# Depthwise-convolution stage of the conformer mixer: gated activations moved from PSUM to SBUF, DVE tap sums moved into PSUM, scratch slots and tap shares reassigned

A Trainium2 kernel in raw Bass, reviewed for correctness before it was run.

## The reference

~~~python
import jax, jax.numpy as jnp
from jax import lax
import numpy as np
D_MODEL = 2048
BATCH = 1
SEQ = 256
DEPTH = 2
CHUNK = 64
N_MIXERS = 2
N_LAYERS_A = (DEPTH + 1) // 2
N_LAYERS_B = DEPTH // 2
CONV_A_WIDTH = 31
CONV_B_WIDTH = 3
D_FF = 4 * D_MODEL
PLE_DIM = 256
EPS = 1e-6
kernel_name = "hybrid_conformer_shortconv_trunk"
def rmsnorm(x, g):
    xf = x.astype(jnp.float32)
    r = lax.rsqrt(jnp.mean(xf * xf, axis=-1, keepdims=True) + EPS)
    return (xf * r).astype(x.dtype) * g
def causal_depthwise_conv(x, w):
    k_width, channels = w.shape
    return lax.conv_general_dilated(
        x, w[:, None, :],
        window_strides=(1,),
        padding=[(k_width - 1, 0)],
        dimension_numbers=("NWC", "WIO", "NWC"),
        feature_group_count=channels)
def conformer_conv_module(u, w_pw1, b_pw1, w_dw, b_dw, g_norm, w_pw2, b_pw2):
    a = jnp.einsum("bsd,de->bse", u, w_pw1) + b_pw1
    val, gate = jnp.split(a, 2, axis=-1)
    v = val * jax.nn.sigmoid(gate)
    v = causal_depthwise_conv(v, w_dw) + b_dw
    v = rmsnorm(v, g_norm)
    v = jax.nn.silu(v)
    return jnp.einsum("bsd,de->bse", v, w_pw2) + b_pw2
def short_gated_conv(u, w_in, w_conv, w_out):
    bcv = jnp.einsum("bsd,de->bse", u, w_in)
    gate_b, gate_c, v = jnp.split(bcv, 3, axis=-1)
    y = gate_b * causal_depthwise_conv(gate_c * v, w_conv)
    return jnp.einsum("bsd,de->bse", y, w_out)
def squared_relu_mlp(u, w1, w2):
    hdn = jnp.square(jax.nn.relu(jnp.einsum("bsd,df->bsf", u, w1)))
    return jnp.einsum("bsf,fd->bsd", hdn, w2)
def per_layer_embedding(h, p_i, g_norm, w_proj, w_gate):
    e = jnp.einsum("bsk,kd->bsd", p_i, w_proj)
    g = jax.nn.sigmoid(jnp.einsum("bsd,de->bse", rmsnorm(h, g_norm), w_gate))
    return g * e
def setup_inputs(seed: int = 0) -> dict:
    key = jax.random.key(seed)
    ks = jax.random.split(key, 24)
    def nrm(k, shape, scale):
        return jax.random.normal(k, shape, jnp.float32) * scale
    def gain(k, shape):
        return 1.0 + 0.05 * jax.random.normal(k, shape, jnp.float32)
    D = D_MODEL
    return {
        "x": nrm(ks[0], (BATCH, SEQ, D), 1.0),
        "p": nrm(ks[1], (DEPTH, BATCH, SEQ, PLE_DIM), 1.0),
        "norm_mix": gain(ks[2], (DEPTH, D)),
        "norm_mlp": gain(ks[3], (DEPTH, D)),
        "norm_ple": gain(ks[4], (DEPTH, D)),
        "cf_w_pw1": nrm(ks[5], (N_LAYERS_A, D, 2 * D), D ** -0.5),
        "cf_b_pw1": nrm(ks[6], (N_LAYERS_A, 2 * D), 0.02),
        "cf_w_dw": nrm(ks[7], (N_LAYERS_A, CONV_A_WIDTH, D), CONV_A_WIDTH ** -0.5),
        "cf_b_dw": nrm(ks[8], (N_LAYERS_A, D), 0.02),
        "cf_norm": gain(ks[9], (N_LAYERS_A, D)),
        "cf_w_pw2": nrm(ks[10], (N_LAYERS_A, D, D), D ** -0.5),
        "cf_b_pw2": nrm(ks[11], (N_LAYERS_A, D), 0.02),
        "sc_w_in": nrm(ks[12], (N_LAYERS_B, D, 3 * D), D ** -0.5),
        "sc_w_conv": nrm(ks[13], (N_LAYERS_B, CONV_B_WIDTH, D), CONV_B_WIDTH ** -0.5),
        "sc_w_out": nrm(ks[14], (N_LAYERS_B, D, D), D ** -0.5),
        "mlp_w1": nrm(ks[15], (DEPTH, D, D_FF), D ** -0.5),
        "mlp_w2": nrm(ks[16], (DEPTH, D_FF, D), D_FF ** -0.5),
        "ple_w_proj": nrm(ks[17], (DEPTH, PLE_DIM, D), PLE_DIM ** -0.5),
        "ple_w_gate": nrm(ks[18], (DEPTH, D, D), D ** -0.5),
        "norm_final": gain(ks[19], (D,)),
    }
def reference(x, p, norm_mix, norm_mlp, norm_ple,
              cf_w_pw1, cf_b_pw1, cf_w_dw, cf_b_dw, cf_norm, cf_w_pw2, cf_b_pw2,
              sc_w_in, sc_w_conv, sc_w_out,
              mlp_w1, mlp_w2, ple_w_proj, ple_w_gate, norm_final):
    h = x
    for i in range(DEPTH):
        j = i // N_MIXERS
        u = rmsnorm(h, norm_mix[i])
        if i % N_MIXERS == 0:
            m = conformer_conv_module(u, cf_w_pw1[j], cf_b_pw1[j], cf_w_dw[j], cf_b_dw[j],
                                      cf_norm[j], cf_w_pw2[j], cf_b_pw2[j])
        else:
            m = short_gated_conv(u, sc_w_in[j], sc_w_conv[j], sc_w_out[j])
        h = h + m
        h = h + squared_relu_mlp(rmsnorm(h, norm_mlp[i]), mlp_w1[i], mlp_w2[i])
        h = h + per_layer_embedding(h, p[i], norm_ple[i], ple_w_proj[i], ple_w_gate[i])
    return rmsnorm(h, norm_final)
_drawn_inputs = setup_inputs
def setup_inputs(seed=0):
    import zlib
    import numpy as np
    out = dict(_drawn_inputs(seed))
    spreads = {}
    factors = {'norm_ple': 6.696, 'cf_b_pw1': 3.682}
    for name, (base, spread) in spreads.items():
        noise = np.random.default_rng([zlib.crc32(name.encode()), seed]).standard_normal(out[name].shape)
        drawn = base * np.exp(spread * noise) if base else spread * noise
        out[name] = __import__('jax').numpy.asarray(drawn.astype(out[name].dtype))
    for name, factor in factors.items():
        out[name] = (out[name] * factor).astype(out[name].dtype)
    return out
~~~

## The kernel before

This version failed with a data race:

~~~text
PsumBankConflict: PSUM bank conflict (core 0): DVE READ(tp) and the earlier Activation READ(tp) both use PSUM bank 6, partitions 0-31, and nothing orders them: the earlier instruction is Activation instruction #31 and engine DVE is only synchronized with Activation instructions through #26. Two engines may not access one 2048-byte PSUM bank within the same 32-partition quadrant at the same time, reads included and whether or not their bytes overlap (here partitions 0-127 on Activation and 0-127 on DVE): the bank is one single-ported RAM per partition and the hardware does not arbitrate. On trn2 the NEFF runs to completion and NRT reports TRAINIUM_NC_ERROR_TYPE_PSUM_COLLISION (NRT_EXEC_COMPLETED_WITH_ERR, code 1004), a colliding read can return corrupted data and a colliding Activation or DVE write is mostly dropped; measured for every pairing of a PE write, an Activation read or write and a DVE read or write in one block, clean across quadrants and across banks. Order the two with a semaphore wait, or put them on different banks. (neuron-cc's scheduler fences such pairs, in a pass concourse does not run; Tile serializes the accesses to each PSUM bank.)
Prior Instruction I-6414 : ACT Activation out=[dt.float32@vpad_set+888:[[1144, 128], [1, 256]]] in=[dt.float32@tp_set+28:[[1024, 128], [1, 256]], 0, dt.float32@vec_rows_set+448:[[720, 128], [16, 1]], 0] func=ActivationFunctionType.Copy  update:S[made_ready]++1
[cut]
~~~

Parts that the change does not touch are left out, as marked.

~~~python
from contextlib import ExitStack
import concourse.bass as bass
from concourse import mybir
F32 = mybir.dt.float32
F32R = mybir.dt.float32r
ALU = mybir.AluOpType
ACT = mybir.ActivationFunctionType
AX = mybir.AxisListType
P = 128
EPS = 1e-6
NB = 512
KC = 16
HALVES = 8
TILES = 4
BLOCKS = 4
SLOTS = 4
FIELDS = ("b", "a", "T", "x", "o", "t", "xh", "s", "hd")
class Place:
    def __init__(self, n):
        self.b, self.a, self.T, self.x, self.o, self.t, self.xh, self.s, self.hd = (n[f] for f in FIELDS)
    def counts(self):
        return dict(zip(FIELDS, (self.b, self.a, self.T, self.x, self.o, self.t, self.xh, self.s, self.hd)))
class Unit(Place):
    def __init__(self, kind, at, per):
        super().__init__(at)
        self.kind, self.per = kind, dict(per)
# ... lines 27 to 35 left out
class Steps:
    def __init__(self, engine, sem):
        self.engine, self.sem, self.n, self.emitted = engine, sem, 0, 0
    def mark(self, instruction):
        instruction.then_inc(self.sem, 1)
        self.n = self.n + 1
        self.emitted += 1
        return self.n
    def wait(self, n=None):
        self.engine.wait_ge(self.sem, self.n if n is None else n)
    def loop(self, i, start, per):
        self.kept = (self.n, self.emitted, start, per)
        if per:
            self.n = self.n + (i - start) * per
    def end(self, stop):
        n, emitted, start, per = self.kept
        assert self.emitted - emitted == per, (self.emitted - emitted, per)
        self.n = n + (stop - start) * per
def trunk(nc, t_in, out):
    x, p = t_in["x"], t_in["p"]
    _, SEQ, D = x.shape
    DEPTH, _, _, PLE = p.shape
    WA = t_in["cf_w_dw"].shape[1]
    WB = t_in["sc_w_conv"].shape[1]
    assert SEQ == 2 * P and D == KC * P == BLOCKS * NB and DEPTH == 2 and PLE == 2 * P
    GROUPS = t_in["mlp_w1"].shape[2] // D
    PAD = WA - 1
    UNITS = 8
    UC = 2 * P
    CHUNKS = 2 * UNITS
    RPG = P // KC
    ROW_DW, ROW_BDW, ROW_CFN = 0, 4 * RPG, 4 * RPG + 1
    ROW_MIX, ROW_MLP, ROW_PLE, ROW_SC = 4 * RPG + 2, 4 * RPG + 4, 4 * RPG + 6, 5 * RPG
    ROW_BV = ROW_SC + WB
    ROW_BG = ROW_BV + 1
    NROWS = ROW_BG + 1
    ROW_LOADS = 10
    POOL_TAPS = 6
    SHARE = 3 * D // 8
    Q = P // TILES
    staged = nc.dram_tensor("staged", [P, 2 * NB], F32).ap()
# ... lines 77 to 84 left out
    RES = dict(T=1, x=1, o=1, t=1, xh=4, s=1)
    pw2 = place("pw2", RES)
    HID = dict(T=1, x=1, o=1, t=1, xh=1, hd=1)
# ... lines 88 to 104 left out
    NORM_CONV, NORM_MLP, NORM_PLE, NORM_WIN, NORM_FINAL = 1, (2, 5), (3, 6), 4, 7
# ... lines 106 to 108 left out
    with ctx:
        def sb(name, shape, dt=F32):
            return ctx.enter_context(nc.sbuf_tensor(name, shape, dt))
        def sem(name):
            return ctx.enter_context(nc.semaphore(name))
# ... lines 114 to 116 left out
        def early(name, shape):
            return front.enter_context(nc.sbuf_tensor(name, shape, F32))
# ... lines 119 to 123 left out
        X = [(sb("a_hi", [P, KC, 2 * P], F32R), sb("a_lo", [P, KC, 2 * P], F32R))]
# ... lines 125 to 135 left out
        zb = work[:, 0:2, :]
        val = work[:, 2:4, :]
        bias2 = work[:, :, :].rearrange("p c n -> p (c n)")
        prows = sb("prows", [P, DEPTH, 2, PLE])
        ones_rb = sb("ones_rb", [P, P + 2 * P])
        pT = sb("pT", [P, 2 * DEPTH, 2 * P])
        turned = prows[:, :, :, :].rearrange("p l m n -> p (l m n)").rearrange("p (k t) -> p k t", t=Q)
        xt = pT[:, :, :].rearrange("p c n -> p (c n)")
        xt_cols = xt.rearrange("p (m c n) -> p c m n", m=2, c=4)
        vec_rows = sb("vec_rows", [P, NROWS * KC])
        vec = vec_rows[:, :].rearrange("p (r c) -> p c r", c=KC)
        sq_sum = sb("sq_sum", [P, 2 * P])
        ident = sb("ident", [P, P])
        ss = sb("ss", [P, 2, BLOCKS])
        rinv = sb("rinv", [P, 2])
        mean = sb("mean", [P, 2])
        fin = sb("fin", [P, 2])
        fin_t = sb("fin_t", [P, 2])
        table_t = sb("table_t", [P, 3])
        odd = res[:, :, 2 * P:4 * P]
        part_sum = res[:, :, 0:2 * P]
        made = vpad[:, :, PAD:PAD + 2 * P]
        table = sb("table", [P, 3 + 2 * BLOCKS])
        root = sb("root", [P, 2])
        ones = ones_rb[:, 0:P]
        rb = ones_rb[:, P:3 * P]
        sig = zb.rearrange("p m (c n) -> p (m c) n", n=2 * P)
        sq = val.rearrange("p m (c n) -> p (m c) n", n=2 * P)
        y3 = zb.rearrange("p m (c n) -> p (m c) n", n=2 * P)
        rb_parts = res[:, 0, 0:2 * P], res[:, 1, 0:2 * P]
        acc = ctx.enter_context(nc.psum_tensor("acc", [P, 6, NB], F32))
        tp = ctx.enter_context(nc.psum_tensor("tp", [P, 4, 2 * P], F32))
        def x_banks(j):
            return tp if j == BLOCKS - 1 else acc[:, 2 * j:2 * j + 2, :].rearrange("p a (c n) -> p (a c) n", n=2 * P)
        gated = tp[:, :, :].rearrange("p (b c) n -> p b (c n)", b=2)[:, :, 0:PAD + 2 * P]
        junk, junk2 = (tp[:, 2 * i:2 * i + 2, :].rearrange("p c n -> p (c n)") for i in range(2))
        ssb = tp[:, 2, :]
        vec_banks = [acc[:, b, :] for b in range(2)]
        diag = work[:, 0, 0:2 * P].rearrange("p (m q) -> p m q", m=2)
        rinv_banks = acc[:, 2, 0:2 * P]
        def emb_pair(e):
            return acc[:, 2 * (e % 3):2 * (e % 3) + 2, :]
        raw_ready = [sem(f"raw_ready{q}") for q in range(TILES)]
        gate_w = [[sem(f"gate_w{r}{q}") for q in range(TILES)] for r in range(2)]
        val_w = [[sem(f"val_w{r}{q}") for q in range(TILES)] for r in range(2)]
        wproj_ready, xs_ready = sem("wproj_ready"), sem("xs_ready")
        diag_ready, spread_done, sum_done = sem("diag_ready"), sem("spread_done"), sem("sum_done")
        ss_act, ss_dve = sem("ss_act"), sem("ss_dve")
        taps_ready, taps_done = sem("taps_ready"), sem("taps_done")
        made_ready, made_used, added = sem("made_ready"), sem("made_used"), sem("added")
        relu_ready, sq_half, biased = sem("relu_ready"), sem("sq_half"), sem("biased")
        gate_done, val_done, sigm_ready, glu_done = (
            sem("gate_done"), sem("val_done"), sem("sigm_ready"), sem("glu_done"))
        conv_done, pt_done, pt_ready = sem("conv_done"), sem("pt_done"), sem("pt_ready")
        hi_ready, lo_ready, half_used = sem("hi_ready"), sem("lo_ready"), sem("half_used")
        acc_free = sem("acc_free")
        res_ready = sem("res_ready")
        tp_done, operand_ready = sem("tp_done"), sem("operand_ready")
        tr_ready, staged_ready, xt_ready = sem("tr_ready"), sem("staged_ready"), sem("xt_ready")
        xhi_ready, y_ready = sem("xhi_ready"), sem("y_ready")
        ss_ready, junk_written = sem("ss_ready"), sem("junk_written")
        vpad_ready, conv_dve = sem("vpad_ready"), sem("conv_dve")
        ones_ready, silu_ready = sem("ones_ready"), sem("silu_ready")
        n_ready, y_full, y3_ready = sem("n_ready"), sem("y_full"), sem("y3_ready")
        mean_ready, root_ready = sem("mean_ready"), sem("root_ready")
        sq_ready, sq_used, emb_done = sem("sq_ready"), sem("sq_used"), sem("emb_done")
        const_ready, rows_ready, p_ready, vec_ready = (
            sem("const_ready"), sem("rows_ready"), sem("p_ready"), sem("vec_ready"))
        x_ready = [sem(f"x_ready{j}") for j in range(BLOCKS)]
        bias2_ready, x_copied_a, x_copied_v = sem("bias2_ready"), sem("x_copied_a"), sem("x_copied_v")
# ... lines 206 to 217 left out
        def _(sp):
            def tile(b, q, src):
                sp.wait_ge(lo_ready, HALVES * b - HALVES + 2 * q + 2)
                nc.sync.dma_start(raw[:, q, :, :], src).then_inc(raw_ready[q], 16)
            def load(b, w, col, row=0, back=None):
                for q in range(TILES):
# ... lines 224 to 255 left out
            def stage_product(j):
                stage(win.T + 2 * j)
                for m in range(2):
                    nc.sync.dma_start(vpad[:, :, PAD + m * P:PAD + m * P + P],
                                      staged[:, m * NB:(m + 1) * NB].rearrange("p (c n) -> p c n", n=P)
                                      ).then_inc(vpad_ready, 16)
            def load_win(next_j, product, gated):
                for part, first, back in ((0, D, product), (1, 2 * D, gated), (2, 0, None)):
                    load(win.b - 3 + 3 * next_j + part, t_in["sc_w_in"][0], next_j * NB + first - NB, back=back)
# ... lines 265 to 306 left out
        def _(pe):
            def transpose_group(parts, dst=tp):
                for c, m, src in parts:
                    last = nc.tensor.transpose(dst[:, c, m * P:(m + 1) * P], src, ident[:, :])
                last.then_inc(tp_done, 1)
            def half(b, e, pair, xhi, xlo, chunks, first, last):
                pe.wait_ge(lo_ready, HALVES * b + e + 1)
                for m in range(2):
# ... lines 315 to 344 left out
            def params():
                pe.wait_ge(rows_ready, 16 * ROW_LOADS)
                pe.wait_ge(x_copied_a, 1)
                for g, used in enumerate((P, P, P, (WA % RPG) * KC, P, (NROWS % RPG) * KC)):
                    last = nc.tensor.transpose(vec_banks[g // 4][:, (g % 4) * P:(g % 4) * P + used],
                                               rows[0:used, g, :], ident[0:used, 0:used])
                last.then_inc(vec_ready, 1)
            for j in range(BLOCKS):
                if j == BLOCKS - 1:
# ... lines 354 to 387 left out
            for e in range(HALVES):
# ... lines 389 to 392 left out
                if e == 5:
                    pe.wait_ge(sq_used, CHUNKS)
                    nc.tensor.matmul(ssb, ones, sq_sum[:, :], start=True, stop=True).then_inc(sum_done, 1)
                if e >= 3:
                    pe.wait_ge(acc_free, e - 2)
# ... lines 398 to 428 left out
            for e in range(HALVES):
                pe.wait_ge(lo_ready, HALVES * (g1.b + BLOCKS - 1) + (e + 1 if e < SLOTS - 1 else HALVES))
                mm = last_half(0, e)
            mm.then_inc(m_done, 1)
# ... lines 433 to 436 left out
        def _(act):
            def split_hi(b, e):
# ... lines 439 to 441 left out
                nc.scalar.activation(whi[:, e % SLOTS, :, :],
                                     raw[:, e // 2, 2 * (e % 2):2 * (e % 2) + 2, :],
                                     ACT.Copy).then_inc(hi_ready, 1)
            def squares(n, src, j):
                for m in range(2):
                    if m:
# ... lines 448 to 450 left out
                    ins = nc.scalar.activation(junk, src(m), ACT.Square,
                                               accum_out=ss[:, m, bass.ds(j, 1)])
                    ins.then_inc(ss_ready if m else junk_written, 1)
            def process(r):
                if r.kind == "hidden":
# ... lines 456 to 459 left out
                    for m in range(2):
# ... lines 461 to 464 left out
                        if m:
                            nc.scalar.sem_inc(acc_free, 1)
                        nc.scalar.activation(res[:, m, :], zb[:, m, :], ACT.Square).then_inc((sq_half, res_ready)[m], 1)
                if r.kind in ("gate", "gate_last"):
                    first = 2 if r.kind == "gate" else 2 + BLOCKS
# ... lines 470 to 473 left out
                    for m in range(2):
                        last = nc.scalar.activation(zb[:, m:m + 1, :], acc[:, bass.ds(2 * r.pair + m, 1), :],
                                                    ACT.Sigmoid, scale=rinv[:, m:m + 1])
                    last.then_inc(acc_free, 1)
                if r.kind in ("pw2", "mlp_out", "w_out"):
                    keep(r)
# ... lines 480 to 484 left out
            def operand_hi(x, j, dst, gain=None):
                act.wait_ge(xt_ready, 16 * x + 16)
                if gain is None:
                    nc.scalar.activation(by_halves(dst[0])[:, bass.ds(4 * j, 4), :, :], xt_cols,
                                         ACT.Copy).then_inc(xhi_ready, 1)
                    return
                for c in range(4):
                    nc.scalar.activation(
                        by_halves(dst[0])[:, bass.ds(4 * j + c, 1), :, :], xt_cols[:, c:c + 1, :, :], ACT.Copy,
                        scale=vec[:, bass.ds(4 * j + c, 1), gain]).then_inc(xhi_ready, 1)
            def run(b, before=None, after=None, between=None):
                for e in range(HALVES):
# ... lines 497 to 501 left out
                if after:
                    after()
            def take_root(n, src=None, dst=None):
                act.wait_ge(mean_ready, n + 1)
                nc.scalar.activation(root[:, :] if dst is None else dst, mean[:, :] if src is None else src,
# ... lines 507 to 551 left out
            def x_copy(j):
                act.wait_ge(tp_done, j + 1)
                nc.scalar.activation(xT[:, 4 * j:4 * j + 4, :], x_banks(j)[:, :, :], ACT.Copy).then_inc(x_copied_a, 1)
            x_square(0, 0, pT[:, 0:2, :].rearrange("p c n -> p (c n)"))
            x_square(0, 1, work[:, 0, :])
            x_copy(0)
            x_square(1, 0, res[:, 0, :])
            x_square(2, 0, res[:, 1, :])
            x_square(3, 0, pT[:, 2:4, :].rearrange("p c n -> p (c n)"))
            x_copy(2)
            take_root(0)
            act.wait_ge(vec_ready, 1)
            for bank in range(2):
                used = (WA * KC, (NROWS - ROW_BDW) * KC)[bank]
                last = nc.scalar.activation(vec_rows[:, bank * ROW_BDW * KC:bank * ROW_BDW * KC + used],
                                            vec_banks[bank][:, 0:used], ACT.Copy)
            last.then_inc(vec_ready, 1)
            for l in range(DEPTH):
                nc.scalar.dma_start(prows[:, l, :, :],
                                    p[l, 0].rearrange("(m q) n -> q m n", q=P)).then_inc(p_ready, 16)
            def gate_sigmoid(n):
                act.wait_ge(gate_done, n + 1)
                if n >= 4:
                    act.wait_ge(glu_done, n - 3)
                nc.scalar.activation(sig[:, n % 4, :], acc[:, n % 3, 0:UC], ACT.Sigmoid,
                                     bias=vec[:, n, ROW_BG:ROW_BG + 1]).then_inc(sigm_ready, 1)
            def first_taps(n):
                act.wait_ge(glu_done, n + 1)
                if n >= 2:
                    act.wait_ge(conv_done, n - 1)
                nc.scalar.activation(conv[:, n, :], gated[:, n % 2, 0:2 * P], ACT.Identity,
                                     scale=vec[:, n, ROW_DW:ROW_DW + 1],
                                     bias=vec[:, n, ROW_BDW:ROW_BDW + 1]).then_inc(taps_ready, 1)
                nc.scalar.activation(odd[:, n % 2, :], gated[:, n % 2, 1:1 + 2 * P], ACT.Copy,
                                     scale=vec[:, n, ROW_DW + 1:ROW_DW + 2]).then_inc(taps_ready, 1)
            def pool_products(n):
                for i in range(POOL_TAPS):
                    k, t = WA - POOL_TAPS + i, n * POOL_TAPS + i
                    if t >= 4:
                        act.wait_ge(made_used, t - 3)
                    nc.scalar.activation(made[:, t % 4, :], gated[:, n % 2, k:k + 2 * P], ACT.Copy,
                                         scale=vec[:, n, ROW_DW + k:ROW_DW + k + 1]).then_inc(made_ready, 1)
            def conv_square(n):
                act.wait_ge(conv_done, n + 1)
                if n >= 4:
                    act.wait_ge(sq_used, n - 3)
                nc.scalar.activation(sq[:, n % 4, :], conv[:, n, :], ACT.Square).then_inc(sq_ready, 1)
            def embedding_out(e):
                act.wait_ge(emb_done, e + 1)
                nc.scalar.activation(emb[:, e // BLOCKS, :, (e % BLOCKS) * NB:(e % BLOCKS + 1) * NB],
                                     emb_pair(e), ACT.Copy).then_inc(acc_free, 1)
            for n in range(CHUNKS):
                gate_sigmoid(n)
                if n == 0:
                    act.wait_ge(pt_done, 1)
                    nc.scalar.activation(pT[:, :, :], tp[:, :, :], ACT.Copy).then_inc(pt_ready, 1)
                if n == CHUNKS - 1:
                    nc.scalar.activation(table[:, 1:2], ident[:, 0:1], ACT.Sqrt)
                first_taps(n)
                pool_products(n)
                if n >= 1:
                    conv_square(n - 1)
            for e in range(SLOTS):
                split_hi(pw2.b, e)
            for e in range(3):
                embedding_out(e)
            conv_square(CHUNKS - 1)
            embedding_out(3)
            def silu_sigmoid(i):
                act.wait_ge(n_ready, i + 1)
                if i >= 4:
                    act.wait_ge(y_full, i - 3)
                nc.scalar.activation(work[:, i % 4, :], conv[:, 2 * i:2 * i + 2, :].rearrange("p c n -> p (c n)"),
                                     ACT.Sigmoid).then_inc(silu_ready, 1)
            def silu_hi(i):
                act.wait_ge(y_full, i + 1)
                nc.scalar.activation(X[1][0][:, 2 * i:2 * i + 2, :], conv[:, 2 * i:2 * i + 2, :],
                                     ACT.Copy).then_inc(xhi_ready, 1)
            take_root(NORM_CONV, *rb_parts)
            nc.scalar.activation(table[:, 2 + 2 * BLOCKS:], ident[:, 0:1], ACT.Sigmoid)
# ... lines 632 to 647 left out
            def short_out_hi(j):
                act.wait_ge(y3_ready, j + 1)
                nc.scalar.activation(X[0][0][:, bass.ds(4 * j, 4), :], y3, ACT.Copy).then_inc(xhi_ready, 1)
            run_behind(win.b, Result(gate[0], BLOCKS - 1), X[1], ROW_MIX + 1, NORM_WIN)
            run(win.b + 1)
# ... lines 653 to 665 left out
            def late_split_hi(b, e):
# ... lines 667 to 669 left out
                nc.scalar.activation(late_hi[:, e - SLOTS, :, :],
                                     raw[:, e // 2, 2 * (e % 2):2 * (e % 2) + 2, :],
                                     ACT.Copy).then_inc(hi_ready, 1)
            r = Result(g1, BLOCKS - 2)
            for e in range(SLOTS - 1):
# ... lines 675 to 680 left out
            last = Result(g1, BLOCKS - 1)
            act.wait_ge(res_ready, last.t)
            for m in range(2):
                act.wait_ge(m_done, m + 1)
                nc.scalar.activation(zb[:, m, :], acc[:, 2 + m, :], ACT.Sigmoid,
                                     scale=rinv[:, m:m + 1]).then_inc(m_sig, 1)
                nc.scalar.activation(table_t[:, m:m + 1], ident[:, 0:1], ACT.Sqrt)
                act.wait_ge(ss_ready, last.s)
                act.wait_ge(m_res, m + 1)
                nc.scalar.activation((junk, junk2)[m], res[:, m, :], ACT.Square,
# ... lines 691 to 696 left out
                nc.scalar.activation(h[:, m, 0:SHARE], h[:, m, 0:SHARE], ACT.Copy,
                                     scale=fin[:, m:m + 1]).then_inc(out_act, 1)
        @block.vector
        def _(dve):
# ... lines 701 to 713 left out
            def scaled(dst, pair, bias_row=None):
                for m in range(2):
# ... lines 716 to 718 left out
                    else:
                        last = nc.vector.scalar_tensor_tensor(
                            dst[:, m:m + 1, :], pair_half(pair, m), rinv[:, m:m + 1],
                            bias[:, bias_row:bias_row + 1, :], ALU.mult, ALU.add)
                last.then_inc(acc_free, 1)
            def process(r):
                if r.kind in ("hidden", "gate", "gate_last"):
# ... lines 726 to 729 left out
                if r.kind == "add":
                    dve.wait_ge(ss_ready, r.s)
                    nc.vector.tensor_tensor(here, both, here, ALU.add).then_inc(acc_free, 1)
                    return
                if r.kind == "pw2":
                    dve.wait_ge(biased, r.j + 1)
                dve.wait_ge(tr_ready, r.T)
                dve.wait_ge(ss_ready, r.s)
                nc.vector.tensor_tensor(res[:, :, :], both, here, ALU.add).then_inc(acc_free, 1)
                dve.wait_ge(acc_free, r.a + 1)
                nc.vector.sem_inc(res_ready, 1)
            def add_bias(r):
                dve.wait_ge(bias2_ready, 16)
                nc.vector.tensor_tensor(h[:, :, cols(r.j)], h[:, :, cols(r.j)],
                                        bias2[:, cols(r.j)].unsqueeze(1).to_broadcast([P, 2, NB]),
                                        ALU.add).then_inc(biased, 1)
            def add_gated(r):
                dve.wait_ge(acc_free, r.a + 1)
                steps.mark(nc.vector.tensor_tensor(zb, zb, emb[:, 0 if r.kind == "gate" else 1, :, cols(r.j)],
                                                   ALU.mult))
                steps.wait()
                dve.wait_ge(tr_ready, r.T)
                dve.wait_ge(ss_ready, r.s)
                nc.vector.tensor_tensor(res[:, :, :], zb, h[:, :, cols(r.j)], ALU.add).then_inc(res_ready, 1)
                if r.kind == "gate_last":
                    dve.wait_ge(res_ready, r.t + 1)
# ... lines 756 to 769 left out
            def operand_lo(xh, j, dst, gain=None):
# ... lines 771 to 775 left out
                else:
                    for c in range(4):
                        dve.wait_ge(xhi_ready, xh + c + 1)
                        last = nc.vector.scalar_tensor_tensor(
                            by_halves(dst[1])[:, bass.ds(4 * j + c, 1), :, :], xt_cols[:, c:c + 1, :, :],
                            vec[:, bass.ds(4 * j + c, 1), gain],
                            by_halves(dst[0])[:, bass.ds(4 * j + c, 1), :, :].bitcast(F32), ALU.mult, ALU.subtract)
                last.then_inc(operand_ready, 1)
            def inverse_root(n, total, m, y, t):
                nc.vector.tensor_scalar(m, total, 1.0 / D, EPS, ALU.mult, ALU.add).then_inc(mean_ready, 1)
                dve.wait_ge(root_ready, n + 1)
                steps.mark(nc.vector.reciprocal(y, t))
                steps.wait()
                steps.mark(nc.vector.tensor_tensor(t, y, y, ALU.mult))
                steps.wait()
                steps.mark(nc.vector.scalar_tensor_tensor(t, t, -0.5, m, ALU.mult, ALU.mult))
                steps.wait()
                steps.mark(nc.vector.scalar_tensor_tensor(y, t, 1.5, y, ALU.add, ALU.mult))
                steps.wait()
            def norm(n, groups):
                dve.wait_ge(ss_ready, groups)
                steps.mark(nc.vector.tensor_reduce(rinv[:, :], ss[:, :, :], AX.X, ALU.add))
                steps.wait()
                inverse_root(n, rinv[:, :], mean[:, :], rinv[:, :], root[:, :])
            def run(b, before=None, after=None, between=None):
# ... lines 801 to 857 left out
            x_square(3)
            dve.wait_ge(ss_dve, 3)
            dve.wait_ge(ss_act, 5)
            norm(0, BLOCKS)
            dve.wait_ge(const_ready, 3)
            for m in range(2):
                last = nc.vector.tensor_scalar(diag[:, m, :], ident[:, :], rinv[:, m:m + 1], None, ALU.mult)
            last.then_inc(diag_ready, 1)
            x_copy(3)
            dve.wait_ge(spread_done, 1)
            steps.mark(nc.vector.tensor_copy(rb, rinv_banks))
            steps.wait()
            dve.wait_ge(vec_ready, 2)
            dve.wait_ge(x_copied_a, 2)
            dve.wait_ge(x_copied_v, 2)
            for k in range(KC):
                nc.vector.scalar_tensor_tensor(xT[:, k, :], xT[:, k, :], vec[:, k, ROW_MIX:ROW_MIX + 1], rb,
                                               ALU.mult, ALU.mult).then_inc(xs_ready, 1)
            def glu(n):
                dve.wait_ge(sigm_ready, n + 1)
                dve.wait_ge(val_done, n + 1)
                if n >= 2:
                    dve.wait_ge(taps_ready, 2 * n - 2)
                    dve.wait_ge(made_ready, POOL_TAPS * (n - 1))
                nc.vector.scalar_tensor_tensor(gated[:, n % 2, PAD:], acc[:, 3 + n % 3, 0:UC],
                                               vec[:, n, ROW_BV:ROW_BV + 1], sig[:, n % 4, :],
                                               ALU.add, ALU.mult).then_inc(glu_done, 1)
            def taps(n):
                last = WA - POOL_TAPS
                for k in range(2, last):
                    if k < 4:
                        dve.wait_ge(taps_ready, 2 * n + k - 1)
                    else:
                        steps.wait(steps.n - 1)
                    o = odd[:, n % 2, :] if k % 2 else conv[:, n, :]
                    ins = nc.vector.scalar_tensor_tensor(o, gated[:, n % 2, k:k + 2 * P],
                                                         vec[:, n, ROW_DW + k:ROW_DW + k + 1], o,
                                                         ALU.mult, ALU.add)
                    if k < last - 2:
                        steps.mark(ins)
                    else:
                        ins.then_inc(taps_done, 1)
            dve.wait_ge(pt_ready, 1)
            steps.mark(nc.vector.memset(gated[:, :, 0:PAD], 0.0))
            steps.wait()
            for n in range(CHUNKS):
                glu(n)
                if n == CHUNKS - 3:
                    nc.vector.sem_inc(lo_ready, HALVES)
                if n == CHUNKS - 1:
                    nc.vector.sem_inc(half_used, HALVES)
                taps(n)
            part, root_b = rb_parts
            split_lo(pw2.b, 0)
            dve.wait_ge(sum_done, 1)
            nc.vector.tensor_scalar(part, ssb, 1.0 / D, EPS, ALU.mult, ALU.add).then_inc(mean_ready, 1)
            dve.wait_ge(root_ready, NORM_CONV + 1)
            steps.mark(nc.vector.reciprocal(rb, root_b))
            steps.wait()
            steps.mark(nc.vector.tensor_tensor(root_b, rb, rb, ALU.mult))
            steps.wait()
            steps.mark(nc.vector.scalar_tensor_tensor(root_b, root_b, -0.5, part, ALU.mult, ALU.mult))
            steps.wait()
            steps.mark(nc.vector.scalar_tensor_tensor(rb, root_b, 1.5, rb, ALU.add, ALU.mult))
            steps.wait()
            def normalise(i):
                dve.wait_ge(conv_done, 2 * i + 2)
                for n in (2 * i, 2 * i + 1):
                    last = nc.vector.scalar_tensor_tensor(conv[:, n, :], conv[:, n, :],
                                                          vec[:, n, ROW_CFN:ROW_CFN + 1], rb,
                                                          ALU.mult, ALU.mult)
                last.then_inc(n_ready, 1)
            def swish(i):
                dve.wait_ge(silu_ready, i + 1)
                g = conv[:, 2 * i:2 * i + 2, :].rearrange("p c n -> p (c n)")
                nc.vector.tensor_tensor(g, g, work[:, i % 4, :], ALU.mult).then_inc(y_full, 1)
            def swish_lo(i):
                dve.wait_ge(xhi_ready, i + 1)
# ... lines 936 to 956 left out
            def c_times_v(j):
                product(win.b + 3 * j + 1, win.a + 3 * j + 1)
                dve.wait_ge(tr_ready, win.T + 2 * j)
                for m in range(2):
                    last = nc.vector.scalar_tensor_tensor(res[:, m:m + 1, :], pair_half(1, m), rinv[:, m:m + 1],
                                                          val[:, m:m + 1, :], ALU.mult, ALU.mult)
                last.then_inc(acc_free, 1)
                dve.wait_ge(acc_free, win.a + 3 * j + 2)
                nc.vector.sem_inc(res_ready, 1)
# ... lines 966 to 973 left out
            def short_taps(j):
                dve.wait_ge(vpad_ready, 32 * j + 32)
                for k in range(WB):
                    if k:
                        steps.wait()
                    for c in range(4):
                        w = vec[:, bass.ds(4 * j + c, 1), ROW_SC + k]
# ... lines 981 to 986 left out
                        if k == WB - 1 and c == 3:
                            ins.then_inc(conv_dve, 1)
                        else:
                            steps.mark(ins)
            def short_out(j):
# ... lines 992 to 994 left out
                steps.mark(nc.vector.tensor_tensor(y3_cols, xt_cols, y3_cols, ALU.mult))
                steps.wait()
                nc.vector.sem_inc(y3_ready, 1)
                dve.wait_ge(xhi_ready, win.xh + j + 1)
# ... lines 999 to 1037 left out
            for m in range(2):
                total, y, t = mean[:, m:m + 1], fin[:, m:m + 1], fin_t[:, m:m + 1]
                dve.wait_ge(m_sig, m + 1)
                steps.mark(nc.vector.tensor_tensor(zb[:, m, :], zb[:, m, :], emb[:, 1, m, tail], ALU.mult))
                steps.wait()
                nc.vector.tensor_tensor(res[:, m, :], zb[:, m, :], h[:, m, tail], ALU.add).then_inc(m_res, 1)
                dve.wait_ge(m_res, m + 1)
                steps.mark(nc.vector.tensor_tensor(h[:, m, tail], res[:, m, :], gains[:, tail], ALU.mult))
                dve.wait_ge(m_ss, m + 1)
                steps.mark(nc.vector.tensor_reduce(total, ss[:, m, :], AX.X, ALU.add))
                steps.wait()
                nc.vector.tensor_scalar(total, total, 1.0 / D, EPS, ALU.mult, ALU.add).then_inc(m_mean, 1)
                dve.wait_ge(m_root, m + 1)
                steps.mark(nc.vector.reciprocal(y, root[:, m:m + 1]))
                steps.wait()
                steps.mark(nc.vector.tensor_tensor(t, y, y, ALU.mult))
                steps.wait()
                steps.mark(nc.vector.tensor_tensor(t, t, total, ALU.mult))
                steps.wait()
                steps.mark(nc.vector.tensor_scalar(t, t, -0.5, 1.5, ALU.mult, ALU.add))
                steps.wait()
                nc.vector.tensor_tensor(y, y, t, ALU.mult).then_inc(m_norm, 1)
                dve.wait_ge(m_norm, m + 1)
                nc.vector.tensor_scalar(h[:, m, SHARE:], h[:, m, SHARE:], y, None, ALU.mult).then_inc(out_dve, 1)
        @block.gpsimd
        def _(pool):
            nc.gpsimd.memset(ident[:, :], 0.0).then_inc(const_ready, 1)
            nc.gpsimd.memset(vpad[:, :, 0:PAD], 0.0).then_inc(const_ready, 1)
            pool.wait_ge(const_ready, 2)
            nc.gpsimd.affine_select(out=ident[:, :], in_=ident[:, :], compare_op=ALU.not_equal, fill=1.0,
                                    base=0, pattern=[[-1, P]], channel_multiplier=1).then_inc(const_ready, 1)
            nc.gpsimd.memset(ones, 1.0).then_inc(ones_ready, 1)
            pool_steps = Steps(pool, pool_step)
            def add_products(n):
                o = part_sum[:, n % 2, :]
                for i in range(1, POOL_TAPS):
                    t = n * POOL_TAPS + i
                    pool.wait_ge(made_ready, t + 1)
                    if i == 1:
                        nc.gpsimd.tensor_tensor(o, made[:, (t - 1) % 4, :], made[:, t % 4, :], ALU.add
                                                ).then_inc(made_used, 2)
                    else:
                        pool.wait_ge(made_used, t)
                        nc.gpsimd.tensor_tensor(o, made[:, t % 4, :], o, ALU.add).then_inc(made_used, 1)
            def join_taps(n):
                o = part_sum[:, n % 2, :]
                pool.wait_ge(made_used, POOL_TAPS * n + POOL_TAPS)
                pool.wait_ge(taps_done, 2 * n + 2)
                pool_steps.mark(nc.gpsimd.tensor_tensor(o, odd[:, n % 2, :], o, ALU.add))
                pool_steps.wait()
                nc.gpsimd.tensor_tensor(conv[:, n, :], conv[:, n, :], o, ALU.add).then_inc(conv_done, 1)
            def add_squares(n):
                pool.wait_ge(sq_ready, n + 1)
                if n:
                    pool.wait_ge(sq_used, n)
                    ins = nc.gpsimd.tensor_tensor(sq_sum[:, :], sq_sum[:, :], sq[:, n % 4, :], ALU.add)
                else:
                    ins = nc.gpsimd.tensor_copy(sq_sum[:, :], sq[:, 0, :])
                ins.then_inc(sq_used, 1)
            for n in range(CHUNKS):
                if n:
                    join_taps(n - 1)
                add_products(n)
                if n >= 2:
                    add_squares(n - 2)
            join_taps(CHUNKS - 1)
            add_squares(CHUNKS - 2)
            add_squares(CHUNKS - 1)
            pool.wait_ge(y_ready, UNITS)
            nc.gpsimd.dma_start(bias2, t_in["cf_b_pw2"][0].partition_broadcast(P)).then_inc(bias2_ready, 16)
_INS = ["x", "p", "norm_mix", "norm_mlp", "norm_ple", "cf_w_pw1", "cf_b_pw1", "cf_w_dw", "cf_b_dw",
        "cf_norm", "cf_w_pw2", "cf_b_pw2", "sc_w_in", "sc_w_conv", "sc_w_out", "mlp_w1", "mlp_w2",
        "ple_w_proj", "ple_w_gate", "norm_final"]
def kernel(**inputs):
    import numpy as _np
    import concourse.bacc as _bacc
    from concourse import mybir as _mybir
# ... lines 1115 to 1117 left out
    for name in _INS:
        a = _np.ascontiguousarray(inputs[name])
        arrays[f"in_{name}"] = a
        args[name] = nc.dram_tensor(f"in_{name}", a.shape, _mybir.dt.from_np(a.dtype), kind="ExternalInput").ap()
    shape = arrays["in_x"].shape
    out = nc.dram_tensor("out_0", shape, _mybir.dt.float32, kind="ExternalOutput").ap()
# ... lines 1124 to 1127 left out
~~~

## The change

The gated activations leave PSUM, where ACT and DVE shared banks, and go into the four padded SBUF slots of `vpad`. ACT and DVE can then read them at the same time. DVE keeps two partial sums per chunk in the two `tp` banks, which it alone uses during the loop, and its last two taps write `odd` and `conv` in SBUF. ACT now makes taps 0 to 5 (the first with the bias) for Pool to add, DVE takes taps 6 to 30, and `sig`, `sq` and `made` share the eight slots of `work`.

~~~diff
--- before.py
+++ after.py
@@ -153,22 +153,22 @@
         fin_t = sb("fin_t", [P, 2])
         table_t = sb("table_t", [P, 3])
         odd = res[:, :, 2 * P:4 * P]
         part_sum = res[:, :, 0:2 * P]
-        made = vpad[:, :, PAD:PAD + 2 * P]
+        slots = work[:, :, :].rearrange("p m (c n) -> p (m c) n", n=2 * P)
+        made = slots[:, 4:8, :]
         table = sb("table", [P, 3 + 2 * BLOCKS])
         root = sb("root", [P, 2])
         ones = ones_rb[:, 0:P]
         rb = ones_rb[:, P:3 * P]
-        sig = zb.rearrange("p m (c n) -> p (m c) n", n=2 * P)
-        sq = val.rearrange("p m (c n) -> p (m c) n", n=2 * P)
+        sig, sq = slots[:, 0:2, :], slots[:, 2:4, :]
         y3 = zb.rearrange("p m (c n) -> p (m c) n", n=2 * P)
         rb_parts = res[:, 0, 0:2 * P], res[:, 1, 0:2 * P]
         acc = ctx.enter_context(nc.psum_tensor("acc", [P, 6, NB], F32))
         tp = ctx.enter_context(nc.psum_tensor("tp", [P, 4, 2 * P], F32))
         def x_banks(j):
             return tp if j == BLOCKS - 1 else acc[:, 2 * j:2 * j + 2, :].rearrange("p a (c n) -> p (a c) n", n=2 * P)
-        gated = tp[:, :, :].rearrange("p (b c) n -> p b (c n)", b=2)[:, :, 0:PAD + 2 * P]
+        conv_sum = tp[:, :, :].rearrange("p (b c) n -> p b c n", b=2)
         junk, junk2 = (tp[:, 2 * i:2 * i + 2, :].rearrange("p c n -> p (c n)") for i in range(2))
         ssb = tp[:, 2, :]
         vec_banks = [acc[:, b, :] for b in range(2)]
         diag = work[:, 0, 0:2 * P].rearrange("p (m q) -> p m q", m=2)
@@ -180,9 +180,9 @@
         val_w = [[sem(f"val_w{r}{q}") for q in range(TILES)] for r in range(2)]
         wproj_ready, xs_ready = sem("wproj_ready"), sem("xs_ready")
         diag_ready, spread_done, sum_done = sem("diag_ready"), sem("spread_done"), sem("sum_done")
         ss_act, ss_dve = sem("ss_act"), sem("ss_dve")
-        taps_ready, taps_done = sem("taps_ready"), sem("taps_done")
+        taps_done = sem("taps_done")
         made_ready, made_used, added = sem("made_ready"), sem("made_used"), sem("added")
         relu_ready, sq_half, biased = sem("relu_ready"), sem("sq_half"), sem("biased")
         gate_done, val_done, sigm_ready, glu_done = (
             sem("gate_done"), sem("val_done"), sem("sigm_ready"), sem("glu_done"))
@@ -570,33 +570,30 @@
                 nc.scalar.dma_start(prows[:, l, :, :],
                                     p[l, 0].rearrange("(m q) n -> q m n", q=P)).then_inc(p_ready, 16)
             def gate_sigmoid(n):
                 act.wait_ge(gate_done, n + 1)
-                if n >= 4:
-                    act.wait_ge(glu_done, n - 3)
-                nc.scalar.activation(sig[:, n % 4, :], acc[:, n % 3, 0:UC], ACT.Sigmoid,
+                if n >= 2:
+                    act.wait_ge(glu_done, n - 1)
+                nc.scalar.activation(sig[:, n % 2, :], acc[:, n % 3, 0:UC], ACT.Sigmoid,
                                      bias=vec[:, n, ROW_BG:ROW_BG + 1]).then_inc(sigm_ready, 1)
-            def first_taps(n):
+            def pool_products(n):
                 act.wait_ge(glu_done, n + 1)
-                if n >= 2:
-                    act.wait_ge(conv_done, n - 1)
-                nc.scalar.activation(conv[:, n, :], gated[:, n % 2, 0:2 * P], ACT.Identity,
-                                     scale=vec[:, n, ROW_DW:ROW_DW + 1],
-                                     bias=vec[:, n, ROW_BDW:ROW_BDW + 1]).then_inc(taps_ready, 1)
-                nc.scalar.activation(odd[:, n % 2, :], gated[:, n % 2, 1:1 + 2 * P], ACT.Copy,
-                                     scale=vec[:, n, ROW_DW + 1:ROW_DW + 2]).then_inc(taps_ready, 1)
-            def pool_products(n):
-                for i in range(POOL_TAPS):
-                    k, t = WA - POOL_TAPS + i, n * POOL_TAPS + i
+                for k in range(POOL_TAPS):
+                    t = n * POOL_TAPS + k
                     if t >= 4:
                         act.wait_ge(made_used, t - 3)
-                    nc.scalar.activation(made[:, t % 4, :], gated[:, n % 2, k:k + 2 * P], ACT.Copy,
-                                         scale=vec[:, n, ROW_DW + k:ROW_DW + k + 1]).then_inc(made_ready, 1)
+                    src, w = vpad[:, n % 4, k:k + 2 * P], vec[:, n, ROW_DW + k:ROW_DW + k + 1]
+                    if k == 0:
+                        ins = nc.scalar.activation(made[:, t % 4, :], src, ACT.Identity, scale=w,
+                                                   bias=vec[:, n, ROW_BDW:ROW_BDW + 1])
+                    else:
+                        ins = nc.scalar.activation(made[:, t % 4, :], src, ACT.Copy, scale=w)
+                    ins.then_inc(made_ready, 1)
             def conv_square(n):
                 act.wait_ge(conv_done, n + 1)
-                if n >= 4:
-                    act.wait_ge(sq_used, n - 3)
-                nc.scalar.activation(sq[:, n % 4, :], conv[:, n, :], ACT.Square).then_inc(sq_ready, 1)
+                if n >= 2:
+                    act.wait_ge(sq_used, n - 1)
+                nc.scalar.activation(sq[:, n % 2, :], conv[:, n, :], ACT.Square).then_inc(sq_ready, 1)
             def embedding_out(e):
                 act.wait_ge(emb_done, e + 1)
                 nc.scalar.activation(emb[:, e // BLOCKS, :, (e % BLOCKS) * NB:(e % BLOCKS + 1) * NB],
                                      emb_pair(e), ACT.Copy).then_inc(acc_free, 1)
@@ -606,9 +603,8 @@
                     act.wait_ge(pt_done, 1)
                     nc.scalar.activation(pT[:, :, :], tp[:, :, :], ACT.Copy).then_inc(pt_ready, 1)
                 if n == CHUNKS - 1:
                     nc.scalar.activation(table[:, 1:2], ident[:, 0:1], ACT.Sqrt)
-                first_taps(n)
                 pool_products(n)
                 if n >= 1:
                     conv_square(n - 1)
             for e in range(SLOTS):
@@ -875,32 +871,31 @@
                                                ALU.mult, ALU.mult).then_inc(xs_ready, 1)
             def glu(n):
                 dve.wait_ge(sigm_ready, n + 1)
                 dve.wait_ge(val_done, n + 1)
-                if n >= 2:
-                    dve.wait_ge(taps_ready, 2 * n - 2)
-                    dve.wait_ge(made_ready, POOL_TAPS * (n - 1))
-                nc.vector.scalar_tensor_tensor(gated[:, n % 2, PAD:], acc[:, 3 + n % 3, 0:UC],
-                                               vec[:, n, ROW_BV:ROW_BV + 1], sig[:, n % 4, :],
+                nc.vector.scalar_tensor_tensor(vpad[:, n % 4, PAD:], acc[:, 3 + n % 3, 0:UC],
+                                               vec[:, n, ROW_BV:ROW_BV + 1], sig[:, n % 2, :],
                                                ALU.add, ALU.mult).then_inc(glu_done, 1)
             def taps(n):
-                last = WA - POOL_TAPS
-                for k in range(2, last):
-                    if k < 4:
-                        dve.wait_ge(taps_ready, 2 * n + k - 1)
+                for k in range(POOL_TAPS, WA):
+                    at, first, last = (k - POOL_TAPS) % 2, k < POOL_TAPS + 2, k >= WA - 2
+                    o, src, w = conv_sum[:, n % 2, at, :], vpad[:, n % 4, k:k + 2 * P], vec[:, n, ROW_DW + k:ROW_DW + k + 1]
+                    if not first:
+                        steps.wait(steps.n - 1)
+                    if first:
+                        ins = nc.vector.tensor_scalar(o, src, w, None, ALU.mult)
+                    elif last:
+                        if n >= 2:
+                            dve.wait_ge(conv_done, n - 1)
+                        end = odd[:, n % 2, :] if at else conv[:, n, :]
+                        ins = nc.vector.scalar_tensor_tensor(end, src, w, o, ALU.mult, ALU.add)
                     else:
-                        steps.wait(steps.n - 1)
-                    o = odd[:, n % 2, :] if k % 2 else conv[:, n, :]
-                    ins = nc.vector.scalar_tensor_tensor(o, gated[:, n % 2, k:k + 2 * P],
-                                                         vec[:, n, ROW_DW + k:ROW_DW + k + 1], o,
-                                                         ALU.mult, ALU.add)
-                    if k < last - 2:
+                        ins = nc.vector.scalar_tensor_tensor(o, src, w, o, ALU.mult, ALU.add)
+                    if last:
+                        ins.then_inc(taps_done, 1)
+                    else:
                         steps.mark(ins)
-                    else:
-                        ins.then_inc(taps_done, 1)
             dve.wait_ge(pt_ready, 1)
-            steps.mark(nc.vector.memset(gated[:, :, 0:PAD], 0.0))
-            steps.wait()
             for n in range(CHUNKS):
                 glu(n)
                 if n == CHUNKS - 3:
                     nc.vector.sem_inc(lo_ready, HALVES)
@@ -1089,9 +1084,9 @@
             def add_squares(n):
                 pool.wait_ge(sq_ready, n + 1)
                 if n:
                     pool.wait_ge(sq_used, n)
-                    ins = nc.gpsimd.tensor_tensor(sq_sum[:, :], sq_sum[:, :], sq[:, n % 4, :], ALU.add)
+                    ins = nc.gpsimd.tensor_tensor(sq_sum[:, :], sq_sum[:, :], sq[:, n % 2, :], ALU.add)
                 else:
                     ins = nc.gpsimd.tensor_copy(sq_sum[:, :], sq[:, 0, :])
                 ins.then_inc(sq_used, 1)
             for n in range(CHUNKS):
~~~

## The check

The check is the build for the chip, then a run in the instruction-level simulator with its race detector on. The run must end, and the outputs must be finite and agree with the reference within bounds. The ways it can end:

A. it passes
B. a data race: two accesses to the same memory (SBUF, PSUM or DRAM) that nothing orders, a PSUM bank conflict among them
C. a semaphore race: a wait that different increments can meet, or an increment or clear that is not ordered with a wait and can change what the wait sees
D. deadlock or hang: instructions wait on each other for ever, whether the build finds the cycle, the simulator stops, or the run times out
E. NaN or inf turns up in an output or on the way
F. wrong values: finite, but they differ from the reference by more than the check allows
G. a read of memory that was never written or still holds another tile's data, or an access out of bounds
H. the build refuses the kernel: no space, an operand or instruction that the hardware rules do not allow, or a check of the builder such as low-precision accumulation
I. the chip stops the program with an error

## The review, before the run

**DVE reading its own output.** This is the riskiest area. `glu(n)` writes `vpad[:, n % 4, PAD:]` on DVE and signals `glu_done`. The next DVE instruction is tap k=6, `tensor_scalar(o, src, w, None, ALU.mult)`, with `src = vpad[:, n % 4, 6:262]`. It reads columns 30 to 261, which `glu` has just written.

The only wait in that path is `if not first: steps.wait(steps.n - 1)`, and k=6 and k=7 are `first`. DVE never waits on `glu_done`.

The old code waited on `taps_ready` at k=2 and k=3. ACT raised that semaphore only after `act.wait_ge(glu_done, n + 1)`, so it also ordered DVE behind its own `glu`. The change removes that semaphore and puts nothing in its place.

Program order on DVE does not make a read-after-write safe: the Trainium skill's VectorE page measured stale tails between consecutive operations with no semaphore. Elsewhere the kernel waits after dependent DVE operations, as in `steps.mark(...)` then `steps.wait()` throughout `inverse_root`, and `dve.wait_ge(m_res, m + 1)` on its own increment.

**End of the tap chain.** Let N be `steps.n` on entry. Taps 6 to 28 are marked N+1 to N+23.
- k=29 waits for N+22, which is k=27. That is correct for `at` = 1.
- k=29 increments `taps_done` and not `steps`, so k=30 also waits for N+22. It reads the sum k=28 wrote, which is N+23.
- That read is unordered too, with one instruction between. The old loop had the same shape at its last tap.

**Checked and found safe**
- `vpad` reuse: `glu(n+4)` waits `sigm_ready` n+5. ACT raises it after `pool_products(n)` in its own order. Taps of chunk n are covered on DVE by the step waits of chunks n+1 to n+3.
- `vpad` padding: Pool zeroes it and DVE waits `const_ready` 3. ACT follows through `glu_done`. `glu` writes only from `PAD`, so the zeros survive.
- `sig`, two slots: `gate_sigmoid(n)` waits `glu_done` n-1, so `glu(n-2)` has read the slot.
- `sq`, two slots: `conv_square(n)` waits `sq_used` n-1, so `add_squares(n-2)` is done. Pool reaches it in trip n without needing this square.
- `made`: six increments per chunk (2+1+1+1+1). The wait `t - 3` frees the product of t-4.
- `work` layout: `sig` 0:2, `sq` 2:4 and `made` 4:8 are disjoint. `silu_sigmoid` overwrites them only after `n_ready`, behind `sum_done` and `conv_done`.
- `tp` banks: PE transposes and the ACT copy finish before `dve.wait_ge(pt_ready, 1)`. In the visible loop only DVE then uses them. `ssb` follows `sq_used` 16, which follows `taps_done` 32. The reported ACT/DVE bank conflict is removed.
- `conv_sum` reuse: chunk n-1's own step waits lie between chunk n-2's last read and chunk n's first write.
- `odd`: the last taps wait `conv_done` n-1, so `join_taps(n-2)` has read the slot.
- `taps_done`: two per chunk, matching `2 * n + 2`.
- Deadlock: `taps(n)` needs `join_taps(n-2)`, and `add_products(n)` needs `taps(n-1)`. ACT trip n needs no later work, so there is no cycle.
- Operands: each DVE instruction has at most one PSUM tensor input, and PSUM writes are fp32.
- Arithmetic: taps 0 to 5 plus 6 to 30 cover all 31. The bias is added once. k=29 goes to `odd` and k=30 to `conv`, and Pool adds both.

**Least trusted place:** the start of `taps(n)`, directly behind `glu(n)`. It should fail already at n=0, k=6, as an unordered DVE write and DVE read of `vpad`. The repair is `dve.wait_ge(glu_done, n + 1)` before the first tap, with k=30 waiting for `steps.n`.

Chances: A 6%, B 88%, C 1%, D 1%, E 0.5%, F 1.5%, G 0.5%, H 1%, I 0.5%.

Forecast: B

## The result

The version failed with a data race.

~~~text
RaceCondition: Single-core race (core 0)
READ(vpad) without proper synchronization with prior op WRITE(vpad) which is DVE instruction #31, but this READ is only synchronized with DVE instructions through #30.
Prior Instruction I-8991 : DVE TensorScalarPtr wait:S[val_done]>=1 out=[dt.float32@vpad_set+30:[[1144, 128], [1, 256]]] in=[dt.float32@acc_set+1536:[[3072, 128], [1, 256]], dt.float32@vec_rows_set+688:[[720, 128], [16, 1]], dt.float32@work_set:[[2048, 128], [1, 256]]] op0=AluOpType.add reverse0=False op1=AluOpType.mult reverse1=False apply_transpose=False is_tensor_scalar_addr=False is_scalar_tensor_tensor=True is_tensor_tensor_scan=False negate_second_output=False  update:S[glu_done]++1
Current Instruction I-8992 : DVE TensorScalarPtr out=[dt.float32@tp_set:[[1024, 128], [1, 256]]] in=[dt.float32@vpad_set+6:[[1144, 128], [1, 256]], dt.float32@vec_rows_set+96:[[720, 128], [16, 1]]] op0=AluOpType.mult reverse0=False op1=AluOpType.bypass reverse1=False apply_transpose=False is_tensor_scalar_addr=False is_scalar_tensor_tensor=False is_tensor_tensor_scan=False negate_second_output=False  update:S[dve_step]++1
~~~

## The repair

A later version passed the same check. Against the failing version:

~~~diff
--- before.py
+++ after.py
@@ -870,23 +870,24 @@
                 nc.vector.scalar_tensor_tensor(xT[:, k, :], xT[:, k, :], vec[:, k, ROW_MIX:ROW_MIX + 1], rb,
                                                ALU.mult, ALU.mult).then_inc(xs_ready, 1)
             def glu(n):
                 dve.wait_ge(sigm_ready, n + 1)
                 dve.wait_ge(val_done, n + 1)
                 nc.vector.scalar_tensor_tensor(vpad[:, n % 4, PAD:], acc[:, 3 + n % 3, 0:UC],
                                                vec[:, n, ROW_BV:ROW_BV + 1], sig[:, n % 2, :],
                                                ALU.add, ALU.mult).then_inc(glu_done, 1)
             def taps(n):
+                dve.wait_ge(glu_done, n + 1)
                 for k in range(POOL_TAPS, WA):
                     at, first, last = (k - POOL_TAPS) % 2, k < POOL_TAPS + 2, k >= WA - 2
                     o, src, w = conv_sum[:, n % 2, at, :], vpad[:, n % 4, k:k + 2 * P], vec[:, n, ROW_DW + k:ROW_DW + k + 1]
                     if not first:
-                        steps.wait(steps.n - 1)
+                        steps.wait(steps.n - 1 if k < WA - 1 else steps.n)
                     if first:
                         ins = nc.vector.tensor_scalar(o, src, w, None, ALU.mult)
                     elif last:
                         if n >= 2:
                             dve.wait_ge(conv_done, n - 1)
                         end = odd[:, n % 2, :] if at else conv[:, n, :]
                         ins = nc.vector.scalar_tensor_tensor(end, src, w, o, ALU.mult, ALU.add)
                     else:
                         ins = nc.vector.scalar_tensor_tensor(o, src, w, o, ALU.mult, ALU.add)
~~~

## Which parts matter

Each of these was run through the same check:

- only the part of the repair at lines 879 to 879 (from `for k in range(POOL_TAPS, WA):`) of the failing version: failed with a data race ("RaceCondition: Single-core race (core 0) / READ(tp) without proper synchronization with prior op WRITE(tp) which is DVE instruction #54, but this READ is only synchronized with DVE instructions through #53. / Prior Instruction I-9036 : DVE TensorScalarPtr wait:S[dve_step]>=27 out=[dt.float32@tp_set:[[1024, 128], [1, 256]]] in=[dt.float32@vpad_set+28:[[1144, 128], [1, 256]], dt.float32@vec_rows_set+448:[[720, 128], [16, 1]], dt.float32@tp_set:[[1024, 128], [1, 256]]] op0=AluOpType.mult reverse0=False op1=AluOpType.add reverse1=False apply_transpose=False ")
- only the part of the repair at lines 883 to 883 (from `steps.wait(steps.n - 1)`) of the failing version: failed with a data race, as before

## Why

**The fault.** Two read-after-write dependencies inside DVE lack a wait that covers the producer. The tool stopped at the first one.

**First race, `glu(n)` to tap 6.** `glu(n)` writes `vpad[:, n % 4, PAD:]` and signals `glu_done`. `taps(n)` follows at once. Its first instruction, k=6, reads `vpad[:, n % 4, k:k + 2 * P]`, columns 6 to 261. `glu` has just written from column 30.

The step wait is under `if not first:`, and k=6 and k=7 are `first`. No printed DVE code waits for `glu_done`.

The message matches n=0. The prior write is `vpad_set+30` with `wait:S[val_done]>=1`, which is `glu(0)`, DVE instruction #31. The read is `vpad_set+6` into `tp_set`, which is k=6. It carries no wait and is ordered only through #30.

The version before waited on `taps_ready` at k=2 and k=3. ACT raised that semaphore after `act.wait_ge(glu_done, n + 1)`, so DVE was also ordered behind its own `glu`. The change deleted that semaphore and left no replacement.

**Second race, tap 28 to tap 30.** `steps.n` counts marked instructions. Before chunk 0 it is 6: five marks in `norm` and one for the `rb` copy.
- Taps 6 to 28 are marked 7 to 29, so k=27 is 28 and k=28 is 29.
- Taps 29 and 30 signal `taps_done` and are not marked, so `steps.n` stays at 29 for both.
- `steps.wait(steps.n - 1)` therefore asks for 28 at both. That is right for k=29, which reads the sum k=27 wrote.
- k=30 reads the sum k=28 wrote, which is mark 29. It waits one short.

With `glu` at #31, tap k is instruction 26 + k. That makes k=27 #53 and k=28 #54.

**What the repair does.** `dve.wait_ge(glu_done, n + 1)` before the loop orders every tap of the chunk behind `glu(n)`, because only the n+1st `glu` brings the count there. `steps.wait(steps.n - 1 if k < WA - 1 else steps.n)` makes k=30 wait for 29, the increment of the instruction it reads from. Both wait on the producer's own completion, so they cure the ordering and do not merely quiet the checker.

**What the runs of parts decide.** Both lines are needed.
- With the `glu_done` wait alone, the `vpad` race is gone. The check then reports a read of `tp` against #54, with synchronization only through #53. The prior instruction there reads `vpad_set+28` under `wait:S[dve_step]>=27`, which is k=28 of chunk 0. The printed text stops before naming the reader, but by the count it is k=30.
- With the wait count alone, the check fails with a data race "as before".

No other line changed, and the repaired version passed. The slot sharing in `work`, the four `vpad` slots, the `tp` sums and the new tap split therefore stand under this check.

**Not settled.** The version before had the same one-short wait at its last tap: k=24 waited for the mark of k=21 while reading what k=22 wrote. Its run stopped at the PSUM bank conflict, so no run shows whether that tap would have been flagged.

## On a chip

Possibly, as wrong values: the Trainium skill's VectorE page measured stale reads between consecutive DVE operations with no semaphore, but its tile case read the writer's tail at once, while tap 6 starts at the head of the slot, so harm for this shape is not shown. For tap 30 the same page says one intervening DVE operation removed the staleness in its measured cases, and tap 29 lies in between, so that one may be an objection of the checker only.

## The review in hindsight

The review was right. The deciding step was to ask what ordered DVE behind its own `glu` once `taps_ready` was gone: "The old code waited on `taps_ready` at k=2 and k=3", and "puts nothing in its place". It named the chunk and tap that the tool reported, n=0 and k=6.

It also counted the marks at the end of the chain and found that k=30 waits for N+22 while reading N+23. The run of the `glu_done` wait alone stopped at exactly that place. Both lines of its proposed repair are the ones that passed.

One citation needs a limit. It cites stale tails as grounds, yet tap 6 reads columns 6 to 261 from the head, and `glu` writes on to column 285. The measured case does not carry over directly, though this does not touch the forecast, which rests on the missing wait.

## What to carry to other kernels

When a cross-engine semaphore is deleted, list every ordering it carried, including an engine being ordered behind its own earlier instruction through another engine's signal. A DVE consumer of a DVE result still needs a wait that covers the producer's completion, or an explicit drain, since program order alone did not satisfy the checker, nor, between directly consecutive operations, the skill's measurements. Where a loop waits on "count minus one" and its last trips stop incrementing that counter, recompute the offset for each of those trips.
